# A change to a kernel

A Trainium2 kernel in Tile for eight cores. Each change is traced through the code before it is run; then its result is given, and at the end why.

## The inputs

From the reference program:

~~~python
D_MODEL = 1024
BATCH = 1
SEQ = 1024
DEPTH = 1
CHUNK = 64
SGU_BLOCK = 128
SGU_WIDTH = D_MODEL
SGU_GROUPS = 8
SGU_GROUP_DIM = SGU_WIDTH // SGU_GROUPS
RWKV_HEAD = 64
RWKV_WIDTH = D_MODEL
RWKV_HEADS = RWKV_WIDTH // RWKV_HEAD
DECAY_LORA = max(32, int(round(1.8 * D_MODEL ** 0.5 / 32)) * 32)
ICLR_LORA = max(32, int(round(1.8 * D_MODEL ** 0.5 / 32)) * 32)
GATE_LORA = max(32, int(round(0.6 * D_MODEL ** 0.8 / 32)) * 32)
D_FF = int(round(8 * D_MODEL / 3 / 128)) * 128
CONV_WIDTH = 3
LN_EPS = 1e-5
GN_EPS = 64e-5
ALPHA = (2.0 * DEPTH) ** 0.25
BETA = (8.0 * DEPTH) ** -0.25
SHIFT_W = 3 * RWKV_WIDTH + DECAY_LORA + ICLR_LORA + GATE_LORA
IN_COLS = 2 * SGU_WIDTH + SHIFT_W + 2 * D_MODEL
IN_SPLITS = [SGU_WIDTH, 2 * SGU_WIDTH, 2 * SGU_WIDTH + SHIFT_W]
RWKV_SPLITS = [RWKV_WIDTH, 2 * RWKV_WIDTH, 3 * RWKV_WIDTH, 3 * RWKV_WIDTH + DECAY_LORA,
               3 * RWKV_WIDTH + DECAY_LORA + ICLR_LORA]
_first_inputs = setup_float32
~~~

The reference program's inputs, by name, type and shape, before any split over the cores:

~~~text
x: bfloat16 [1, 1024, 1024]
ln_in_g: bfloat16 [1024]
ln_in_b: bfloat16 [1024]
w_in: bfloat16 [1, 1024, 7456]
b_gate: bfloat16 [1, 2048]
mu_shift: bfloat16 [1, 3360]
sgu_ln_g: bfloat16 [1, 1024]
sgu_ln_b: bfloat16 [1, 1024]
w_s: bfloat16 [1, 8, 128, 128]
b_s: bfloat16 [1, 8, 128]
w0: bfloat16 [1, 1024]
w2: bfloat16 [1, 64, 1024]
a0: bfloat16 [1, 1024]
a2: bfloat16 [1, 64, 1024]
g2: bfloat16 [1, 160, 1024]
k_k: bfloat16 [1, 1024]
k_a: bfloat16 [1, 1024]
r_k: bfloat16 [1, 16, 64]
lnx_g: bfloat16 [1, 1024]
lnx_b: bfloat16 [1, 1024]
w_o: bfloat16 [1, 1024, 1024]
ln1_g: bfloat16 [1, 1024]
ln1_b: bfloat16 [1, 1024]
w_up: bfloat16 [1, 1024, 5376]
conv_w: bfloat16 [1, 3, 2688]
conv_b: bfloat16 [1, 2688]
w_down: bfloat16 [1, 2688, 1024]
ln2_g: bfloat16 [1, 1024]
ln2_b: bfloat16 [1, 1024]
~~~

## The kernel

This version passes the check below.

~~~python
import numpy as np
import ml_dtypes
from concourse import mybir
import concourse.bass as bass
from concourse.libnrt import PhysicalAddress
from concourse.replica_groups import get_dma_mask_from_physical, logical_to_physical_core_id
F32 = mybir.dt.float32
BF = mybir.dt.bfloat16
AF = mybir.ActivationFunctionType
ALU = mybir.AluOpType
ALPHA = 2.0 ** 0.25
LN_EPS = 1e-5
GN_EPS = 64e-5
CDEC = 0.6065306597126334
ALL8 = ("core_a", "core_b", "hbm")
NF = 21
DFF = 2688
def input_shard_spec():
    s = {k: (None, ALL8) for k in ("sgu_ln_g", "sgu_ln_b", "w0", "a0", "k_k", "k_a", "lnx_g", "lnx_b")}
    s.update({k: (None, None, ALL8) for k in ("w2", "a2", "g2")})
    s["w_s"] = (None, ALL8, None, None)
    s["b_s"] = (None, ALL8, None)
    s["r_k"] = (None, ALL8, None)
    s["x"] = (None, ALL8, None)
    return s
def _tables():
    i = np.arange(128)
    p, t = i[:, None], i[None, :]
    same = (p // 64) == (t // 64)
    s64, t64 = p % 64, np.arange(64)[None, :]
    cols = [
        s64 < t64, s64 <= t64,
        s64 == t64,
        same,
        (s64 == t64) - 1.0 / 64,
    ]
    for l in range(6):
        cols.append((s64 == t64) | (((s64 >> (l + 1)) == (t64 >> (l + 1))) & (((s64 >> l) & 1) == 0) & (((t64 >> l) & 1) == 1)))
    cols.append((s64 == t64) | (((s64 >> 1) == (t64 >> 1)) & ((s64 & 1) == 1) & ((t64 & 1) == 0)))
    cols = [np.broadcast_to(np.asarray(c, dtype=np.float32), (128, c.shape[1])) for c in cols]
    return np.ascontiguousarray(np.concatenate(cols, 1)).astype(ml_dtypes.bfloat16)
def kernel(tc, ins, outs):
    nc = tc.nc
    out = outs[0]
    V, A, G, P, S = nc.vector, nc.scalar, nc.gpsimd, nc.tensor, nc.sync
    groups = [list(range(8))]
    def load(o, i):
        return S.dma_start(out=o, in_=i if isinstance(i, bass.AP) else i[tuple(slice(None) for _ in i.shape)])
    import contextlib
    import itertools
    es = contextlib.ExitStack()
    with es:
        es.enter_context(tc.manual_schedule(engines={mybir.EngineType.Pool, mybir.EngineType.SP}))
        cst = es.enter_context(tc.sbuf_pool(name="cst", bufs=1))
        pj = es.enter_context(tc.psum_pool(name="pj", bufs=2))
        pr = es.enter_context(tc.psum_pool(name="pr", bufs=4))
        pz = es.enter_context(tc.psum_pool(name="pz", bufs=2))
        late = es.enter_context(tc.sbuf_pool(name="late", bufs=1))
        ph1 = contextlib.ExitStack()
        wts = ph1.enter_context(tc.sbuf_pool(name="wts", bufs=1))
        per = ph1.enter_context(tc.sbuf_pool(name="per", bufs=1))
        tmp = ph1.enter_context(tc.sbuf_pool(name="tmp", bufs=2))
        def PJ(dt=F32, shape=(128, 512)):
            return pj.tile(list(shape), dt, name="pjt", tag="pj")
        def PR(dt=F32, shape=(128, 512)):
            return pr.tile(list(shape), dt, name="prt", tag="pr")
        def PZ(shape=(128, 64)):
            return pz.tile(list(shape), F32, name="pzt", tag="pz")
        x2 = ins["x"][0]
        pA = cst.tile([128, 128], BF, name="pA")
        pB = cst.tile([128, 128], BF, name="pB")
        pC = cst.tile([128, 128], BF, name="pC")
        pD = cst.tile([128, 128], BF, name="pD")
        for t in (pA, pD, pC, pB):
            V.memset(t[:], 0.0)
        ident = cst.tile([128, 128], BF, name="ident")
        G.memset(ident[:], 0.0)
        G.affine_select(out=ident[:], in_=ident[:], pattern=[[1, 128]], compare_op=ALU.not_equal, fill=1.0, base=0, channel_multiplier=-1)
        cmask = cst.tile([128, 512], BF, name="cmask")
        G.memset(cmask[:], 1.0)
        G.memset(cmask[:].rearrange("p (n t) -> p n t", t=64)[:, :, 0:1], 0.0)
        nhalf = cst.tile([128, 16], F32, name="nhalf")
        G.memset(nhalf[:], -0.5)
        epsl = cst.tile([128, 1], F32, name="epsl")
        G.memset(epsl[:], LN_EPS)
        table = cst.tile([128, 1], F32, name="table")
        G.memset(table[:], 1.0)
        epsc = cst.tile([128, 1], F32, name="epsc")
        G.memset(epsc[:], GN_EPS)
        ones1 = cst.tile([128, 128], BF, name="ones1")
        G.memset(ones1[:], 1.0)
        wi = ins["w_in"][0].rearrange("(k p) c -> p k c", p=128)
        wp = {}
        wA = late.tile([128, 8, 768], BF, name="wA")
        wAf = wA[:].rearrange("p k c -> p (k c)")
        def part(o, n):
            return wAf[:, o:o + 8 * n].rearrange("p (k c) -> p k c", k=8)
        wpl = {"k": part(2304, 128), "r": part(3328, 128), "v": part(4352, 128)}
        def load_w(nm, base):
            t = wpl[nm] if nm in wpl else wts.tile([128, 8, 128], BF, name="w_" + nm)
            load(t[:], wi[:, :, bass.ds(pid_s * 128 + base, 128)])
            wp[nm] = t
        xo = tmp.tile([128, 1024], BF, name="xo", tag="big", bufs=12)
        for q in range(2):
            A.dma_start(out=xo[:, q * 512:(q + 1) * 512], in_=x2[:, q * 512:(q + 1) * 512])
        A.dma_start(out=pD[0:8, :], in_=ins["ln_in_g"].rearrange("(a b) -> a b", a=8))
        A.dma_start(out=pD[8:16, :], in_=ins["ln_in_b"].rearrange("(a b) -> a b", a=8))
        wlora = part(0, 288)
        LOFF = 2048 + 3072
        load(wlora[:], wi[:, :, LOFF:LOFF + 288])
        load(pA[3:5, :], ins["mu_shift"][0, 3072:3328].rearrange("(s c) -> s c", s=2))
        load(pA[5:6, 0:32], ins["mu_shift"][:, 3328:3360])
        pid_s = S.partition_id()
        load(pA[0:3, :], ins["mu_shift"][0, 0:3072].rearrange("(s c) -> s c", s=3)[:, bass.ds(pid_s * 128, 128)])
        A.dma_start(out=pA[6:7, :], in_=ins["a0"][:, :])
        A.dma_start(out=pA[7:8, :], in_=ins["k_k"][:, :])
        A.dma_start(out=pA[8:9, :], in_=ins["k_a"][:, :])
        A.dma_start(out=pA[9:10, :], in_=ins["w0"][:, :])
        load_w("k", 2048 + 1024)
        load_w("r", 2048)
        def gate_write(ap, dep):
            A.activation(ap, dep, AF.Copy)
        pcol = cst.tile([128, 64], F32, name="pcol")
        pcd = cst.tile([128, 16], F32, name="pcd")
        pcb = cst.tile([128, 84], F32, name="pcb")
        dv = cst.tile([128, 16], F32, name="dv")
        C = lambda i: pcol[:, i:i + 1]
        D = lambda i: dv[:, i:i + 1]
        def cols(dst, src, lo, hi):
            ps = PR(BF, (128, 128))
            P.transpose(ps[:], src[:], ident[:])
            V.tensor_copy(dst[:, lo:hi], ps[:, lo:hi])
            return ps
        def ln_piece(st, src, q, w=256):
            for i in range(q, q + (2 if w == 512 else 1)):
                V.bn_stats(st[:, i, :], src[:, i * 256:(i + 1) * 256])
        def ln_done(st, n, pool, pfx, sqrt=True):
            mv_ = pool.tile([128, 2], F32, name=pfx + "mv")
            V.bn_aggr(mv_[:], st[:].rearrange("p a b -> p (a b)"))
            rs = pool.tile([128, 1], F32, name=pfx + "rs")
            if sqrt:
                A.activation(rs[:], mv_[:, 1:2], AF.Sqrt, bias=epsl[:])
                V.reciprocal(rs[:], rs[:])
            else:
                V.tensor_scalar_add(rs[:], mv_[:, 1:2], LN_EPS)
                G.tensor_tensor(rs[:], rs[:], nhalf[:, 0:1], op=ALU.pow)
            return mv_, rs
        def ln_stats(src, pool, pfx):
            st = pool.tile([128, 2, 6], F32, name=pfx + "st")
            for q in range(2):
                V.bn_stats(st[:, q, :], src[:, q * 512:(q + 1) * 512])
            return ln_done(st, 2, pool, pfx, False)
        xg = [per.tile([128, 9, 4, 128], BF, name="xg%d" % q) for q in range(2)]
        for q in range(2):
            G.memset(xg[q][:, 0, :, 127:128], 0.0)
        lg0 = per.tile([128, 8, 128], BF, name="lg0")
        lg1 = per.tile([128, 8, 256], BF, name="lg1")
        rst = per.tile([128, 8, 48], F32, name="rst")
        mk = cst.tile([128, 8, 128], BF, name="mk")
        cc = ph1.enter_context(tc.collective(replica_groups=groups, shared_outs=[xg[0][:, 1:9], xg[1][:, 1:9], lg0[:], lg1[:], rst[:], mk[:]], sems=6))
        xs = [tmp.tile([128, 4, 128], BF, name="xs%d" % q, tag="s", bufs=13) for q in range(2)]
        xn = per.tile([128, 1024], BF, name="xn")
        cols(pcd, pD, 0, 16)
        mvo, rso = ln_stats(xo[:], per, "lo")
        for q in range(2):
            V.tensor_scalar(xn[:, q * 512:(q + 1) * 512], xo[:, q * 512:(q + 1) * 512], mvo[:, 0:1], rso[:], op0=ALU.subtract, op1=ALU.mult)
            ps = [PR(BF, (128, 256)) for _ in range(2)]
            for k4 in range(4):
                k = q * 4 + k4
                P.transpose(ps[k4 % 2][:, k4 // 2 * 128:(k4 // 2 + 1) * 128], xn[:, k * 128:(k + 1) * 128], ident[:])
            for k4 in range(4):
                k = q * 4 + k4
                src = ps[k4 % 2][:, k4 // 2 * 128:(k4 // 2 + 1) * 128]
                if k % 2 == 0:
                    A.activation(xs[q][:, k4, :], src, AF.Identity, scale=pcd[:, k:k + 1], bias=pcd[:, 8 + k:9 + k])
                else:
                    V.tensor_scalar(xs[q][:, k4, :], src, pcd[:, k:k + 1], pcd[:, 8 + k:9 + k], op0=ALU.mult, op1=ALU.add)
        incs = [cc.remote_dma_broadcast_einops(xg[q][:, 1:9].rearrange("p r k t -> p r (k t)"), xs[q][:].rearrange("p k t -> p (k t)"), remote_sem=cc.sems[q], repeat="R p f -> S p R f") for q in range(2)]
        for q in range(2):
            cc.wait_inc(cc.sems[q], incs[q], acquire=[xg[q][:, 1:9]])
        gate_write(wpl["v"][:, 0, 0:1], xs[1][:, 3, 0:1])
        load_w("v", 2048 + 2048)
        tab = cst.tile([128, 832], BF, name="tab")
        load(tab[:], nc.inline_tensor(_tables(), name="tabs"))
        w2p = cst.tile([128, 128], BF, name="w2p")
        a2p = cst.tile([128, 128], BF, name="a2p")
        V.memset(w2p[64:128, :], 0.0)
        V.memset(a2p[0:64, :], 0.0)
        load(w2p[0:64, :], ins["w2"][0])
        load(a2p[64:128, :], ins["a2"][0])
        g2a = cst.tile([128, 128], BF, name="g2a")
        g2b = cst.tile([32, 128], BF, name="g2b")
        load(g2a[:], ins["g2"][0, 0:128, :])
        load(g2b[:], ins["g2"][0, 128:160, :])
        load(pC[9:10, :], ins["r_k"].rearrange("a h c -> a (h c)"))
        load(pC[10:11, :], ins["lnx_g"])
        load(pC[11:12, :], ins["lnx_b"])
        load(pC[12:14, :], ins["b_gate"][0].rearrange("(s c) -> s c", s=2)[:, bass.ds(pid_s * 128, 128)])
        load(pC[14:15, :], ins["sgu_ln_g"])
        load(pC[33:41, :], ins["ln1_g"].rearrange("o (a b) -> (o a) b", a=8))
        load(pC[41:49, :], ins["ln1_b"].rearrange("o (a b) -> (o a) b", a=8))
        wsr = cst.tile([128, 128], BF, name="wsr")
        load(wsr[:], ins["w_s"][0, 0])
        sgb = cst.tile([128, 128], BF, name="sgb")
        load(sgb[:], ins["sgu_ln_b"][:, :].broadcast_to([128, 128]))
        bsr = cst.tile([1, 128], BF, name="bsr")
        load(bsr[:], ins["b_s"][0])
        load(pB[0:63, :], ins["conv_w"][0].rearrange("w (a b) -> (w a) b", b=128))
        load(pB[63:84, :], ins["conv_b"].rearrange("o (a b) -> (o a) b", b=128))
        def load_bc(dst, nm):
            src = ins[nm].rearrange("(o c) -> o c", o=1) if len(ins[nm].shape) == 1 else ins[nm][:, :]
            load(dst, src.broadcast_to([128, 1024]))
        wo = late.tile([128, 8, 1024], BF, name="wo")
        wur = ins["w_up"][0].rearrange("(k p) c -> p k c", p=128)
        wdr = ins["w_down"][0].rearrange("(f p) c -> p f c", p=128)
        wor = ins["w_o"][0].rearrange("(k p) c -> p k c", p=128)
        wupt = {}
        FCH = 3
        def load_up(pool, c, hv, dep=None):
            t = pool.tile([128, 8, FCH * 128], BF, name="wup%d_%d" % (c, hv))
            if dep is not None:
                G.tensor_copy(t[:, :, 0:1], dep)
            o = hv * DFF + c * FCH * 128
            for q in range(2):
                load(t[:, q * 4:(q + 1) * 4, :], wur[:, q * 4:(q + 1) * 4, o:o + FCH * 128])
            for j in range(FCH):
                wupt[(hv, c * FCH + j)] = (t, j)
        def load_up4():
            for hv in (1, 0):
                o = hv * DFF + 4 * FCH * 128
                t = wA[:, :, hv * 384:(hv + 1) * 384]
                for q in range(2):
                    load(t[:, q * 4:(q + 1) * 4, :], wur[:, q * 4:(q + 1) * 4, o:o + FCH * 128])
                for j in range(FCH):
                    wupt[(hv, 4 * FCH + j)] = (t, j)
        def late_w(dep):
            t = wts.tile([128, 8, 128], BF, name="w_sv")
            G.tensor_copy(t[:, :, 0:1], dep)
            load(t[:], wi[:, :, bass.ds(pid_s * 128 + 1024, 128)])
            wp["sv"] = t
            load_w("gb", 2048 + 3360 + 1024)
            load_w("u", 0)
            load_w("ga", 2048 + 3360)
        def prefetch():
            for q in range(4):
                load(wo[:, q * 2:(q + 1) * 2, :], wor[:, q * 2:(q + 1) * 2, :])
            for c in range(4):
                load_up(late, c, 1)
                load_up(late, c, 0)
            load_up4()
        msk = tab[:, 0:128].rearrange("p (e t) -> p e t", e=2)
        id64 = tab[:, 128:192]
        bone = tab[:, 192:320]
        cmat = tab[:, 320:384]
        moff = tab[:, 384:768].rearrange("p (l t) -> p l t", l=6)
        moff0t = tab[:, 768:832]
        def cols_A():
            ps = cols(pcol, pA, 0, 9)
            V.tensor_scalar(dv[:, 12:13], ps[:, 9:10], 0.5, None, op0=ALU.mult)
            V.tensor_scalar(dv[:, 0:6], pcol[:, 0:6], -1.0, 1.0, op0=ALU.mult, op1=ALU.add)
            V.tensor_scalar(dv[:, 6:7], C(6), 0.5, None, op0=ALU.mult)
            V.tensor_scalar(dv[:, 7:8], C(8), 0.5, None, op0=ALU.mult)
            V.tensor_scalar(dv[:, 8:9], C(8), -0.5, 1.0, op0=ALU.mult, op1=ALU.add)
        def cols_C():
            cols(pcol, pC, 9, 49)
            V.tensor_scalar(dv[:, 9:11], pcol[:, 12:14], 0.5, None, op0=ALU.mult)
            V.tensor_scalar(dv[:, 11:12], C(14), 0.5, None, op0=ALU.mult)
            cols(pcb, pB, 0, 84)
        T5 = 512
        NS = 13
        def proj(w, hf, m=128):
            ps = PJ()
            for k in range(8):
                P.matmul(ps[0:m, :], lhsT=w(k), rhs=xg[k // 4][:, 1 + hf * 4:5 + hf * 4, k % 4, :], start=k == 0, stop=k == 7)
            return ps
        def proj_g(w, hf):
            ps = PJ()
            for k in range(8):
                P.matmul(ps[:], lhsT=w(k), rhs=xg[k // 4][:, 1 + hf * 4:5 + hf * 4, k % 4, :], start=k == 0, stop=k == 7)
                if k % 2 and k < 7:
                    yield
            return ps
        last = {}
        bonr = pA
        def shift_mix(nm, w, i, hf, m=128):
            ps = proj(w, hf, m)
            o = tmp.tile([128, T5], BF, name="mx_" + nm)
            A.activation(o[0:m, :], ps[0:m, :], AF.Identity, scale=dv[0:m, i:i + 1])
            V.scalar_tensor_tensor(o[0:m, 1:T5], ps[0:m, 0:T5 - 1], pcol[0:m, i:i + 1], o[0:m, 1:T5], op0=ALU.mult, op1=ALU.add)
            if hf == 0:
                lt = per.tile([128, 1], F32, name="lt_" + nm)
                V.tensor_scalar(lt[0:m, :], ps[0:m, T5 - 1:T5], pcol[0:m, i:i + 1], None, op0=ALU.mult)
                last[nm] = lt
            else:
                V.tensor_tensor(o[0:m, 0:1], o[0:m, 0:1], last[nm][0:m, :], op=ALU.add)
            return o
        def c3(t):
            return t.rearrange("p (n t) -> p n t", t=64)
        def blk2(ps, n, lhs, rhs, start=True, stop=True):
            for h in range(2):
                sl = slice(64 * h, 64 * h + 64)
                P.matmul(ps(sl), lhsT=lhs(sl), rhs=rhs(sl), start=start, stop=stop, tile_position=(64 * h, 64 * h))
        Zt = per.tile([128, 17, 64], BF, name="Zt")
        V.memset(Zt[:, 0, :], 0.0)
        sgv = per.tile([128, 8, 128], BF, name="sgv")
        stv = per.tile([128, 8, 6], F32, name="stv")
        mixT = per.tile([128, 1024], BF, name="mixT")
        lo = per.tile([128, 3, 128], BF, name="lo")
        pid_d = V.partition_id()
        LC = ((0, 128), (128, 128), (256, 32))
        def lora_own():
            ps = PJ()
            V.memset(ps[:, 258:387], 0.0)
            for j, (c0, m) in enumerate(LC):
                for k in range(8):
                    P.matmul(ps[0:m, j * 129 + 1:j * 129 + 129], lhsT=wlora[:, k, c0:c0 + m], rhs=xs[k // 4][:, k % 4, :], start=k == 0, stop=k == 7)
            warm = PR()
            for _ in range(9):
                P.matmul(warm[:], lhsT=ident[:], rhs=xn[:, 0:512], start=True, stop=True)
            xpv = per.tile([128, 8], BF, name="xpv")
            for q in range(2):
                V.tensor_copy(xpv[:, q * 4:(q + 1) * 4], xg[q][:, bass.ds(pid_d, 1), :, 127].rearrange("p o k -> p (o k)"))
            for j, (c0, m) in enumerate(LC):
                for k in range(8):
                    P.matmul(ps[0:m, j * 129:j * 129 + 1], lhsT=wlora[:, k, c0:c0 + m], rhs=xpv[:, k:k + 1], start=k == 0, stop=k == 7)
            ts = []
            for j in range(3):
                t = tmp.tile([128, 128], BF, name="lt%d" % j, tag="s", bufs=NS)
                V.tensor_scalar(t[:], ps[:, j * 129 + 1:j * 129 + 129], dv[:, 3 + j:4 + j], None, op0=ALU.mult)
                V.scalar_tensor_tensor(t[:], ps[:, j * 129:j * 129 + 128], pcol[:, 3 + j:4 + j], t[:], op0=ALU.mult, op1=ALU.add)
                if j == 0:
                    A.activation(lo[0:64, 0, :], t[0:64, :], AF.Tanh)
                    V.tensor_copy(lo[64:128, 0, :], t[64:128, :])
                else:
                    A.activation(t[:], t[:], AF.Tanh, scale=0.5)
                    V.tensor_scalar(lo[:, j, :], t[:], 0.25, 0.25, op0=ALU.mult, op1=ALU.add)
            inc0 = cc.remote_dma_broadcast_einops(lg0[:], lo[:, 0, :], remote_sem=cc.sems[2], repeat="R p f -> S p R f")
            inc1 = cc.remote_dma_broadcast_einops(lg1[:], lo[:, 1:3, :].rearrange("p a b -> p (a b)"), remote_sem=cc.sems[3], repeat="R p f -> S p R f")
            cc.wait_inc(cc.sems[2], inc0, acquire=[lg0[:]])
            cc.wait_inc(cc.sems[3], inc1, acquire=[lg1[:]])
        def bc_t(ap, n=8, w=64):
            return ap.unsqueeze(1).broadcast_to([128, n, w])
        def bc_n(ap, n=8, w=64):
            return ap.unsqueeze(2).broadcast_to([128, n, w])
        mixed = {}
        def rkv_proj(hf):
            for nm, i in (("k", 1), ("r", 0), ("v", 2)):
                mixed[nm, hf] = shift_mix(nm, lambda k: wp[nm][:, k, :], i, hf)
                yield
        def lgs(hf, j, m=128):
            if j == 0:
                return lg0[0:m, hf * 4:(hf + 1) * 4, :]
            return lg1[0:m, hf * 4:(hf + 1) * 4, (j - 1) * 128:j * 128]
        add_, mul_, khs = {}, {}, {}
        def fill(hf):
            if hf == 0:
                V.tensor_scalar(bonr[:], bone, C(9), None, op0=ALU.mult)
            rkr = tmp.tile([128, T5], BF, name="rkr", tag="s", bufs=NS)
            G.tensor_tensor(rkr[:], mixed["r", hf][:], khs[hf][:], op=ALU.mult)
            pgb = yield from proj_g(lambda k: wp["gb"][:, k, :], hf)
            tgb = tmp.tile([128, T5], BF, name="tgb", tag="s", bufs=NS)
            A.activation(tgb[:], pgb[:], AF.Tanh, scale=0.5, bias=D(10))
            yield
            psg = PJ()
            P.matmul(psg[:], lhsT=g2a[:], rhs=lgs(hf, 1), start=True, stop=False)
            P.matmul(psg[:], lhsT=g2b[:], rhs=lgs(hf, 2, 32), start=False, stop=True)
            gg = tmp.tile([128, T5], BF, name="gg", tag="s", bufs=NS)
            V.scalar_tensor_tensor(gg[:], tgb[:], 1.0, psg[:], op0=ALU.add, op1=ALU.mult)
            mul_[hf] = tmp.tile([128, T5], BF, name="mul")
            V.tensor_scalar(mul_[hf][:], gg[:], C(10), None, op0=ALU.mult)
            yield
            psb = PJ()
            P.matmul(psb[:], lhsT=bonr[:], rhs=rkr[:], start=True, stop=True)
            bn = tmp.tile([128, T5], BF, name="bn")
            V.tensor_tensor(bn[:], mixed["v", hf][:], psb[:], op=ALU.mult)
            V.scalar_tensor_tensor(bn[:], bn[:], C(11), gg[:], op0=ALU.add, op1=ALU.mult)
            yield
            pu = yield from proj_g(lambda k: wp["u"][:, k, :], hf)
            ug = tmp.tile([128, T5], BF, name="ug", tag="s", bufs=NS)
            A.activation(ug[:], pu[:], AF.Gelu)
            yield
            pga = yield from proj_g(lambda k: wp["ga"][:, k, :], hf)
            tga = tmp.tile([128, T5], BF, name="tga", tag="s", bufs=NS)
            A.activation(tga[:], pga[:], AF.Tanh, scale=0.5, bias=D(9))
            yield
            while "norm" not in front:
                yield
            V.scalar_tensor_tensor(ug[:], tga[:], 1.0, ug[:], op0=ALU.add, op1=ALU.mult)
            psz = PJ()
            for b in range(4):
                blk = hf * 4 + b
                P.matmul(psz[:, b * 128:(b + 1) * 128], lhsT=sgv[:, blk, :], rhs=wsT[:], start=True, stop=True)
            zz = tmp.tile([128, T5], BF, name="zz")
            V.scalar_tensor_tensor(zz[:].rearrange("p (b t) -> p b t", b=4), psz[:].rearrange("p (b t) -> p b t", b=4), D(11),
                                   Cz[:].unsqueeze(1).broadcast_to([128, 4, 128]), op0=ALU.mult, op1=ALU.add)
            yield
            V.tensor_tensor(zz[:], zz[:], ug[:], op=ALU.mult)
            V.tensor_tensor(zz[:], zz[:], bn[:], op=ALU.add)
            add_[hf] = zz
        def last_on(eng):
            return next(i for i in reversed(nc.cur_bb.bb.instructions) if i.engine == eng)
        def last_pe():
            return last_on(mybir.EngineType.PE)
        E_DVE, E_ACT = mybir.EngineType.DVE, mybir.EngineType.Activation
        def warm_up(n, after=True, rhs=None):
            with tc.issue_after(last_pe()) if after else contextlib.nullcontext():
                ps = PR()
                for _ in range(n):
                    P.matmul(ps[:], lhsT=ident[:], rhs=wo[:, 0, 0:512] if rhs is None else rhs, start=True, stop=True)
        kst = {}
        zdone = {0}
        def tok(src, rhs, nm):
            ps = PR()
            for n in range(8):
                blk2(lambda s: ps[s, n * 64:(n + 1) * 64], n, lambda s: src(s, n), lambda s: rhs[s, :])
            return ps
        def key_stage(hf):
            kx = mixed["k", hf]
            kr = tmp.tile([128, T5], BF, name="kr", tag="s", bufs=NS)
            V.tensor_scalar(kr[:], kx[:], C(7), None, op0=ALU.mult)
            krs[hf] = kr
            sq = tmp.tile([128, T5], BF, name="sq", tag="s", bufs=NS)
            V.tensor_tensor(sq[:], kr[:], kr[:], op=ALU.mult)
            yield
            pss = PZ()
            for n in range(8):
                blk2(lambda s: pss[s, n:n + 1], n, lambda s: sq[s, n * 64:(n + 1) * 64], lambda s: ones1[s, 0:1])
            gam = tmp.tile([128, 8], F32, name="gam")
            V.tensor_scalar(gam[:], pss[:, 0:8], 1e-24, None, op0=ALU.max)
            V.reciprocal(gam[:], gam[:])
            gn = tmp.tile([128, 8], BF, name="gn")
            V.tensor_scalar(gn[:], gam[:], -1.0, None, op0=ALU.mult)
            mg = tmp.tile([128, 8, 2, 64], BF, name="mg", tag="big", bufs=12)
            for e in range(2):
                G.tensor_tensor(mg[:, :, e, :], bc_t(msk[:, e, :]), bc_n(gn[:]), op=ALU.mult)
            yield
            vx = mixed["v", hf]
            Vt = tmp.tile([128, 8, 64], BF, name="Vt")
            ps = tok(lambda s, n: vx[s, n * 64:(n + 1) * 64], cmat, "v")
            A.activation(Vt[:], c3(ps[:]), AF.Copy)
            kst[hf] = (kr, gn, mg, Vt)
            yield
        front = {}
        pro, kfs, krs = {}, {}, {}
        side_done = {}
        def prologue(hf):
            psz = PR()
            P.matmul(psz[:], lhsT=w2p[:], rhs=lgs(hf, 0), start=True, stop=True)
            th = tmp.tile([128, T5], F32, name="th", bufs=1)
            A.activation(th[:], psz[:], AF.Tanh, scale=0.5, bias=D(12))
            psa = PR()
            P.matmul(psa[:], lhsT=a2p[:], rhs=lgs(hf, 0), start=True, stop=True)
            tha = tmp.tile([128, T5], BF, name="tha", tag="s", bufs=NS)
            A.activation(tha[:], psa[:], AF.Tanh, scale=0.5, bias=D(6))
            V.tensor_scalar(th[:], th[:], 1.0, -0.5 * CDEC, op0=ALU.add, op1=ALU.mult)
            cu = tmp.tile([128, T5], F32, name="cu", bufs=1)
            V.tensor_tensor_scan(cu[:], cmask[:], th[:], 0.0, op0=ALU.mult, op1=ALU.add)
            ic = tmp.tile([128, T5], BF, name="ic", tag="s", bufs=NS)
            G.tensor_scalar(ic[:], tha[:], 0.5, 0.5, op0=ALU.mult, op1=ALU.add)
            kf = tmp.tile([128, T5], BF, name="kf", tag="s", bufs=NS)
            G.tensor_scalar(kf[:], tha[:], D(7), D(8), op0=ALU.mult, op1=ALU.add)
            kfs[hf] = kf
            yield
            yield
            rx = mixed["r", hf]
            kr = krs[hf]
            E1 = tmp.tile([128, 8, 66], BF, name="E1")
            V.memset(E1[:, :, 1:2], 1.0)
            E2 = tmp.tile([128, T5], BF, name="E2")
            PC = tmp.tile([128, 8], F32, name="PC")
            be = tmp.tile([128, T5], BF, name="be")
            V.tensor_tensor(be[:], kr[:], ic[:], op=ALU.mult)
            A.activation(E1[:, :, 2:66], c3(cu[:]), AF.Exp)
            A.activation(E2[:], cu[:], AF.Exp, scale=-1.0)
            yield
            A.activation(PC[:], c3(cu[:])[:, :, 63], AF.Exp)
            AR = tmp.tile([128, 8, 2, 64], BF, name="AR", tag="big", bufs=12)
            V.tensor_tensor(AR[:, :, 0, :], c3(kr[:]), E1[:, :, 1:65], op=ALU.mult)
            V.tensor_tensor(AR[:, :, 1, :], c3(rx[:]), E1[:, :, 2:66], op=ALU.mult)
            V.tensor_tensor(be[:], be[:], E2[:], op=ALU.mult)
            yield
            kh = tmp.tile([128, T5], BF, name="kh")
            khs[hf] = kh
            kt = tmp.tile([128, T5], BF, name="kt")
            NA = tmp.tile([128, 8, 2, 64], BF, name="NA", tag="big", bufs=12)
            Rr = tmp.tile([128, 8, 128], BF, name="Rr", tag="big", bufs=12)
            Bt = tmp.tile([128, 8, 64], BF, name="Bt")
            Kt = tmp.tile([128, 8, 64], BF, name="Kt")
            pro[hf] = (PC, AR, be, kh, kt, E2, NA, Rr, Bt, Kt)
        def pair(dst, st_, AR, mask):
            for q in range(2):
                ps = PR()
                for n4 in range(4):
                    n = q * 4 + n4
                    blk2(lambda s: ps[s, n4 * 128:(n4 + 1) * 128], n, lambda s: st_[s, n * 64:(n + 1) * 64], lambda s: AR[s, n, :, :])
                V.tensor_tensor(dst[:, q * 4:(q + 1) * 4].rearrange("p n e t -> p n (e t)"), ps[:].rearrange("p (n e) -> p n e", n=4), mask(q), op=ALU.mult)
        def side(hf):
            while hf not in pro:
                yield
            PC, AR, be, kh, kt, E2, NA, Rr, Bt, Kt = pro[hf]
            kr, gn, mg, Vt = kst[hf]
            kx = mixed["k", hf]
            kf = kfs[hf]
            V.tensor_tensor(kh[:], kx[:], kf[:], op=ALU.mult)
            V.tensor_tensor(kt[:], kh[:], E2[:], op=ALU.mult)
            yield
            ps = tok(lambda s, n: AR[s, n, 0, :], id64, "a")
            A.activation(Rr[:, :, 0:64], c3(ps[:]), AF.Copy)
            yield
            pair(NA, kt, AR, lambda q: tab[:, 0:128].unsqueeze(1).broadcast_to([128, 4, 128]))
            yield
            ps = tok(lambda s, n: be[s, n * 64:(n + 1) * 64], id64, "b")
            V.tensor_tensor(Bt[:], c3(ps[:]), bc_n(gn[:]), op=ALU.mult)
            yield
            ps = tok(lambda s, n: kt[s, n * 64:(n + 1) * 64], id64, "k")
            A.activation(Kt[:], c3(ps[:]), AF.Copy)
            yield
            ps = PR()
            for n in range(8):
                blk2(lambda s: ps[s, n * 64:(n + 1) * 64], n, lambda s: NA[s, n, 0, :], lambda s: Vt[s, n, :])
            A.activation(Rr[:, :, 64:128], c3(ps[:]), AF.Copy)
            side_done[hf] = True
        def rwkv_half(hf):
            t0 = hf * T5
            PC, AR, be, kh, kt, E2, NA, Rr, Bt, Kt = pro[hf]
            kr, gn, mg, Vt = kst[hf]
            QA = tmp.tile([128, 8, 2, 64], BF, name="QA", tag="big", bufs=12)
            pair(QA, be, AR, lambda q: mg[:, q * 4:(q + 1) * 4].rearrange("p n e t -> p n (e t)"))
            V.tensor_tensor(QA[:, :, 0, :], QA[:, :, 0, :], bc_t(id64), op=ALU.add)
            yield
            L = tmp.tile([128, 8, 64], BF, name="L")
            ps = tok(lambda s, n: QA[s, n, 0, :], id64, "l")
            A.activation(L[:], c3(ps[:]), AF.Copy)
            Tt = tmp.tile([128, 8, 64], BF, name="Tt0", tag="s", bufs=NS)
            V.tensor_tensor(Tt[:], QA[:, :, 0, :], bc_t(moff[:, 0, :]), op=ALU.mult)
            yield
            Tm = tmp.tile([128, 8, 64], BF, name="Tm0", tag="s", bufs=NS)
            V.tensor_tensor(Tm[:], L[:], bc_t(moff0t), op=ALU.mult)
            for l in range(1, 6):
                yield
                W = tmp.tile([128, 8, 64], BF, name="W%d" % (l % 2), tag="s", bufs=NS)
                ps = PR()
                for n in range(8):
                    blk2(lambda s: ps[s, n * 64:(n + 1) * 64], n, lambda s: L[s, n, :], lambda s: Tt[s, n, :])
                V.tensor_tensor(W[:], c3(ps[:]), bc_t(moff[:, l, :]), op=ALU.mult)
                yield
                Tt2 = tmp.tile([128, 8, 64], BF, name="Tt%d" % (l % 2), tag="s", bufs=NS)
                ps = PR()
                for n in range(8):
                    o_ = lambda s: ps[s, n * 64:(n + 1) * 64]
                    blk2(o_, n, lambda s: Tm[s, n, :], lambda s: W[s, n, :])
                A.activation(Tt2[:], c3(ps[:]), AF.Copy)
                if l < 5:
                    Tm2 = tmp.tile([128, 8, 64], BF, name="Tm%d" % (l % 2), tag="s", bufs=NS)
                    ps = PR()
                    for n in range(8):
                        o_ = lambda s: ps[s, n * 64:(n + 1) * 64]
                        blk2(o_, n, lambda s: W[s, n, :], lambda s: Tm[s, n, :])
                    A.activation(Tm2[:], c3(ps[:]), AF.Copy)
                    Tm = Tm2
                Tt = Tt2
            while hf not in side_done:
                yield
            yield
            X = tmp.tile([128, 8, 128], BF, name="X", tag="big", bufs=12)
            for q in range(2):
                ps = PR()
                for n4 in range(4):
                    n = q * 4 + n4
                    blk2(lambda s: ps[s, n4 * 128:(n4 + 1) * 128], n, lambda s: Tt[s, n, :], lambda s: Rr[s, n, :])
                A.activation(X[:, q * 4:(q + 1) * 4, :], ps[:].rearrange("p (n e) -> p n e", n=4), AF.Copy)
            yield
            MT = tmp.tile([128, 8, 64], BF, name="MT")
            ps = PR()
            for n in range(8):
                o_ = lambda s: ps[s, n * 64:(n + 1) * 64]
                blk2(o_, n, lambda s: X[s, n, 0:64], lambda s: Bt[s, n, :], True, False)
                blk2(o_, n, lambda s: id64[s, :], lambda s: id64[s, :], False, True)
            A.activation(MT[:], c3(ps[:]), AF.Copy)
            yield
            RA = tmp.tile([128, 8, 64], BF, name="RA")
            ps = PR()
            for n in range(8):
                blk2(lambda s: ps[s, n * 64:(n + 1) * 64], n, lambda s: X[s, n, 0:64], lambda s: QA[s, n, 1, :])
            V.tensor_tensor(RA[:], c3(ps[:]), AR[:, :, 1, :], op=ALU.add)
            yield
            def outputs(n0, n1):
                w_, tl = (n1 - n0) * 64, slice(t0 + n0 * 64, t0 + n1 * 64)
                hs_ = slice(n0 * 64, n1 * 64)
                psy = PR()
                for n in range(n0, n1):
                    o_ = lambda s: psy[s, (n - n0) * 64:(n - n0 + 1) * 64]
                    blk2(o_, n, lambda s: X[s, n, 64:128], lambda s: QA[s, n, 1, :], True, False)
                    blk2(o_, n, lambda s: Vt[s, n, :], lambda s: NA[s, n, 1, :], False, False)
                    blk2(o_, n, lambda s: Zt[s, hf * 8 + n, :], lambda s: RA[s, n, :], False, True)
                y = tmp.tile([128, T5], BF, name="y", tag="s", bufs=NS)
                A.activation(y[:, 0:w_], psy[:, 0:w_], AF.Copy)
                yield
                if n0:
                    warm_up(2, False)
                ysq = tmp.tile([128, T5], BF, name="ysq", tag="s", bufs=NS)
                V.tensor_tensor(ysq[:, 0:w_], y[:, 0:w_], y[:, 0:w_], op=ALU.mult)
                psv = PZ()
                for n in range(n1 - n0):
                    blk2(lambda s: psv[s, n:n + 1], n, lambda s: ysq[s, n * 64:(n + 1) * 64], lambda s: ones1[s, 0:1])
                rsd = tmp.tile([128, 8], F32, name="rsd")
                r_ = rsd[:, 0:n1 - n0]
                if hf == 0:
                    V.tensor_scalar(r_, psv[:, 0:n1 - n0], 1.0 / 64, GN_EPS, op0=ALU.mult, op1=ALU.add)
                    G.tensor_tensor(r_, r_, nhalf[:, 0:n1 - n0], op=ALU.pow)
                    yield
                    yield
                else:
                    while "fills" not in front:
                        yield
                    A.activation(r_, psv[:, 0:n1 - n0], AF.Sqrt, scale=1.0 / 64, bias=epsc[:])
                    V.reciprocal(r_, r_)
                V.tensor_tensor(y[:, 0:w_], y[:, 0:w_], mul_[hf][:, hs_], op=ALU.mult)
                Dg = tmp.tile([128, 8, 64], BF, name="Dg", tag="s", bufs=NS)
                V.tensor_tensor(Dg[:, 0:n1 - n0, :], bc_t(id64, n1 - n0), bc_n(r_, n1 - n0), op=ALU.mult)
                if n0:
                    warm_up(2, False)
                yield
                psr = PR()
                P.matmul(psr[:, 0:w_], lhsT=bone, rhs=Dg[:, 0:n1 - n0, :].rearrange("p a b -> p (a b)"), start=True, stop=True)
                V.tensor_tensor(y[:, 0:w_], y[:, 0:w_], psr[:, 0:w_], op=ALU.mult)
                while hf not in add_:
                    yield
                V.tensor_tensor(mixT[:, tl], y[:, 0:w_], add_[hf][:, hs_], op=ALU.add)
                if n0:
                    warm_up(7, False)
            early = None
            for n in range(8):
                g = hf * 8 + n
                if g == 15:
                    break
                while g not in zdone:
                    yield
                ps = PZ()
                o_ = lambda s: ps[s, 0:64]
                blk2(o_, n, lambda s: Bt[s, n, :], lambda s: X[s, n, 64:128], True, False)
                blk2(o_, n, lambda s: Kt[s, n, :], lambda s: Vt[s, n, :], False, False)
                blk2(o_, n, lambda s: MT[s, n, :], lambda s: Zt[s, g, :], False, True)
                V.tensor_scalar(Zt[:, g + 1, :], ps[:, 0:64], PC[:, n:n + 1], None, op0=ALU.mult)
                zdone.add(g + 1)
                if hf == 1 and n == 4:
                    early = outputs(0, 5)
                if early is not None:
                    next(early, None)
                yield
            if early is None:
                yield from outputs(0, 8)
            else:
                yield from itertools.zip_longest(early, outputs(5, 8))
        def sgu_v(hf):
            ps = PJ()
            for b in range(4):
                blk = hf * 4 + b
                for k in range(8):
                    P.matmul(ps[:, b * 128:(b + 1) * 128], lhsT=xg[k // 4][:, 1 + blk, k % 4, :], rhs=wp["sv"][:, k, :], start=k == 0, stop=k == 7)
                if b < 3:
                    yield
            yield
            while 1 not in pro:
                yield
            A.activation(sgv[:, hf * 4:(hf + 1) * 4, :].rearrange("p a b -> p (a b)"), ps[:], AF.Gelu)
            for b in range(4):
                V.bn_stats(stv[:, hf * 4 + b, :], sgv[:, hf * 4 + b, :])
        wsT = per.tile([128, 128], BF, name="wsT")
        Cz = per.tile([128, 128], F32, name="Cz")
        def sgu_consts():
            ps = PR(BF, (128, 128))
            P.transpose(ps[:], wsr[:], ident[:])
            V.tensor_copy(wsT[:], ps[:])
            V.memset(wsT[64:128, 0:64], 0.0)
            yield
            ps = PR(F32, (128, 128))
            P.matmul(ps[:], lhsT=sgb[:], rhs=wsT[:], start=True, stop=False)
            P.matmul(ps[:], lhsT=ones1[0:1, :], rhs=bsr[:], start=False, stop=True)
            V.tensor_scalar(Cz[:], ps[:], 0.5, None, op0=ALU.mult)
        cols_A()
        lora_own()
        late_w(lg1[:, :, 0:1])
        rk0, rk1, pr0, ks0 = rkv_proj(0), rkv_proj(1), prologue(0), key_stage(0)
        next(rk0)
        next(ks0)
        next(rk0)
        next(pr0)
        with tc.issue_after(last_pe()):
            next(rk0)
            lp0 = last_pe()
            next(ks0)
        with tc.issue_after(last_on(E_ACT)):
            for _ in pr0:
                pass
        for _ in ks0:
            pass
        ra = rwkv_half(0)
        for _ in range(2):
            next(ra)
        with tc.issue_after(lp0):
            for _ in rk1:
                pass
        def half1():
            yield from key_stage(1)
            yield from prologue(1)
            yield
            yield from rwkv_half(1)
        lnb0 = [tmp.tile([128, 1024], BF, name="lnb0", tag="big", bufs=12) for _ in range(2)]
        load_bc(lnb0[0][:], "ln_in_g")
        load_bc(lnb0[1][:], "ln_in_b")
        prefetch()
        xa = cst.tile([128, 1024], F32, name="xa")
        def sgu_front():
            cols_C()
            cz_ = sgu_consts()
            next(cz_)
            v0, v1 = sgu_v(0), sgu_v(1)
            for v_ in (v0, v1):
                for _ in range(4):
                    next(v_)
                    yield
            yield from cz_
            yield from v0
            yield
            yield from v1
            inc = cc.remote_dma_broadcast_einops(rst[:], stv[:].rearrange("p a b -> p (a b)"), remote_sem=cc.sems[4], repeat="R p f -> S p R f")
            cc.wait_inc(cc.sems[4], inc, acquire=[rst[:]])
            front["done"] = True
            yield
            yield
        mvv = per.tile([128, 8, 2], F32, name="mvv")
        rsv = per.tile([128, 8], F32, name="rsv")
        def sgu_stats():
            while "done" not in front:
                yield
            for _ in range(4):
                yield
            with tc.issue_after(last_on(E_DVE)):
                for b in range(8):
                    V.bn_aggr(mvv[:, b, :], rst[:, :, b * 6:(b + 1) * 6])
            V.tensor_scalar(rsv[:], mvv[:, :, 1], LN_EPS, None, op0=ALU.add)
            G.tensor_tensor(rsv[:], rsv[:], nhalf[:, 0:8], op=ALU.pow)
            nmr = per.tile([128, 8], F32, name="nmr")
            G.tensor_tensor(nmr[:], mvv[:, :, 0], rsv[:], op=ALU.mult)
            G.tensor_scalar(nmr[:], nmr[:], -1.0, None, op0=ALU.mult)
            for blk in range(8):
                if blk % 2 == 0:
                    yield
                if blk in (1, 3):
                    A.activation(sgv[:, blk, :], sgv[:, blk, :], AF.Identity, scale=rsv[:, blk:blk + 1], bias=nmr[:, blk:blk + 1])
                    continue
                G.tensor_scalar(sgv[:, blk, :], sgv[:, blk, :], mvv[:, blk, 0:1], rsv[:, blk:blk + 1], op0=ALU.subtract, op1=ALU.mult)
            front["norm"] = True
        def run(mains, filler, first):
            live = list(mains)
            fl = filler
            rnd = 0
            while live or fl is not None:
                for g_ in list(live) or [half_1]:
                    if g_ in live and next(g_, live) is live:
                        live.remove(g_)
                    if fl is not None and rnd >= first:
                        for _ in range(quota(rnd, g_, live)):
                            if fl is not None and next(fl, live) is live:
                                fl = None
                rnd += 1
        def fills():
            yield from sgu_front()
            yield from fill(0)
            yield
            yield from fill(1)
            G.tensor_tensor(xa[:], xn[:], lnb0[0][:], op=ALU.mult)
            G.tensor_tensor(xa[:], xa[:], lnb0[1][:], op=ALU.add)
            lnw = per.tile([128, 1], F32, name="lnw")
            A.activation(lnw[:], epsc[:], AF.Sqrt)
            front["fills"] = True
        half_1 = half1()
        def quota(rnd, g_, live):
            if g_ is half_1:
                return 1 if ra in live else 2
            return 1 if g_ is ra and rnd >= 9 else 0
        with tc.manual_schedule(engines={mybir.EngineType.PE, mybir.EngineType.Activation}):
            run([ra, half_1, side(0), side(1), sgu_stats()], fills(), 0)
        inc = cc.remote_dma_broadcast_einops(mk[:], mixT[:].rearrange("p (s f) -> p s f", s=8), remote_sem=cc.sems[5], rearrange="R p s f -> s p R f")
        cc.wait_inc(cc.sems[5], inc, acquire=[mk[:]])
        ph1.close()
        per = es.enter_context(tc.sbuf_pool(name="per2", bufs=1, reuse_waits="tile"))
        load_up(per, 5, 1, mk[:, :, 0:1])
        load_up(per, 5, 0)
        wdn = per.tile([128, NF, 1024], BF, name="wdn")
        lnbc = per.tile([128, 4, 1024], BF, name="lnbc")
        tmp = es.enter_context(tc.sbuf_pool(name="tmp2", bufs=3))
        h1 = per.tile([128, 1024], F32, name="h1", tag="hh")
        l1st = per.tile([128, 4, 6], F32, name="l1st")
        for c0, w in ((0, 512), (512, 256), (768, 256)):
            ps = PR()
            for k in range(8):
                P.matmul(ps[:, 0:w], lhsT=mk[:, k, :], rhs=wo[:, k, c0:c0 + w], start=k == 0, stop=k == 7)
            V.scalar_tensor_tensor(h1[:, c0:c0 + w], xa[:, c0:c0 + w], ALPHA, ps[:, 0:w], op0=ALU.mult, op1=ALU.add)
            ln_piece(l1st, h1, c0 // 256, w)
        warm_up(8)
        mv1, rs1 = ln_done(l1st, 4, per, "l1")
        nb1 = per.tile([128, 1], F32, name="nb1")
        x1n = per.tile([128, 1024], BF, name="x1n")
        V.tensor_scalar(nb1[:], mv1[:, 0:1], rs1[:], -1.0, op0=ALU.mult, op1=ALU.mult)
        V.tensor_scalar(x1n[:, 0:512], h1[:, 0:512], mv1[:, 0:1], rs1[:], op0=ALU.subtract, op1=ALU.mult)
        A.activation(x1n[:, 512:1024], h1[:, 512:1024], AF.Identity, scale=rs1[:], bias=nb1[:])
        x1T = per.tile([128, 8, 130], BF, name="x1T")
        for q in range(2):
            ps = [PR(BF, (128, 256)) for _ in range(2)]
            for k4 in range(4):
                k = q * 4 + k4
                P.transpose(ps[k4 % 2][:, k4 // 2 * 128:(k4 // 2 + 1) * 128], x1n[:, k * 128:(k + 1) * 128], ident[:])
            for k4 in range(4):
                k = q * 4 + k4
                src = ps[k4 % 2][:, k4 // 2 * 128:(k4 // 2 + 1) * 128]
                if k % 2:
                    A.activation(x1T[:, k, 2:130], src, AF.Identity, scale=C(33 + k), bias=C(41 + k))
                else:
                    V.tensor_scalar(x1T[:, k, 2:130], src, C(33 + k), C(41 + k), op0=ALU.mult, op1=ALU.add)
        hs = per.tile([128, 16], BF, name="hs")
        V.tensor_copy(hs[:].rearrange("p (k t) -> p k t", k=8), x1T[:, :, 128:130])
        hr = per.tile([128, 9, 16], BF, name="hr")
        V.memset(hr[:, 0, :], 0.0)
        with tc.collective(replica_groups=groups, shared_outs=[hr[:, 1:9, :]], sems=1) as cc:
            (recv,) = cc.sems
            inc = cc.remote_dma_broadcast_einops(hr[:, 1:9, :], hs[:], remote_sem=recv, repeat="R p f -> S p R f")
            cc.wait_inc(recv, inc, acquire=[hr[:, 1:9, :]])
        pid_v = V.partition_id()
        V.tensor_copy(x1T[:, :, 0:2], hr[:, bass.ds(pid_v, 1), :].rearrange("p o (k t) -> p (o k) t", k=8))
        load_up(per, 6, 1, hr[:, 1:9, 0:1])
        load_up(per, 6, 0)
        for c in range(7):
            load(wdn[:, c * 3:(c + 1) * 3, :], wdr[:, c * 3:(c + 1) * 3, :])
        for i, nm in enumerate(("ln1_g", "ln1_b", "ln2_g", "ln2_b")):
            load_bc(lnbc[:, i, :], nm)
        yall = [per.tile([128, 8, w_], BF, name="yall%d" % q) for q, w_ in enumerate((256, 256, 512))]
        for t in yall:
            G.memset(t[:], 0.0)
        x1r = per.tile([128, 1024], F32, name="x1r")
        G.tensor_tensor(x1r[:], x1n[:], lnbc[:, 0, :], op=ALU.mult)
        G.tensor_tensor(x1r[:], x1r[:], lnbc[:, 1, :], op=ALU.add)
        vT = per.tile([128, NF, 128], BF, name="vT")
        hT = per.tile([128, NF, 128], BF, name="hT")
        W_ = lambda i, f: pcb[:, i * NF + f:i * NF + f + 1]
        def wsl(hv, f, k):
            t, j = wupt[(hv, f)]
            return t[:, k, j * 128:(j + 1) * 128]
        def val(f):
            ps = PJ(F32, (128, 128))
            for k in range(8):
                P.matmul(ps[:], lhsT=wsl(1, f, k), rhs=x1T[:, k, 2:130], start=k == 0, stop=k == 7)
            A.activation(vT[:, f, :], ps[:], AF.Copy)
        def gate(f):
            ps = PR(F32, (128, 130))
            for k in range(8):
                P.matmul(ps[:], lhsT=wsl(0, f, k), rhs=x1T[:, k, :], start=k == 0, stop=k == 7)
            t = tmp.tile([128, 128], F32, name="cv")
            A.activation(t[:], ps[:, 2:130], AF.Identity, scale=W_(2, f), bias=W_(3, f))
            V.scalar_tensor_tensor(t[:], ps[:, 1:129], W_(1, f), t[:], op0=ALU.mult, op1=ALU.add)
            V.scalar_tensor_tensor(t[:], ps[:, 0:128], W_(0, f), t[:], op0=ALU.mult, op1=ALU.add)
            ge = tmp.tile([128, 128], BF, name="ge")
            A.activation(ge[:], t[:], AF.Gelu)
            V.tensor_tensor(hT[:, f, :], ge[:], vT[:, f, :], op=ALU.mult)
        LEAD = 6
        for f in range(LEAD):
            val(f)
        for f in range(NF):
            gate(f)
            if f + LEAD < NF:
                val(f + LEAD)
        A.activation(table[:], table[:], AF.Sqrt)
        h2 = per.tile([128, 1024], F32, name="h2", tag="hh")
        l2st = per.tile([128, 4, 6], F32, name="l2st")
        lp = None
        for i, (c0, w) in enumerate(((0, 512), (512, 256), (768, 256))):
            ps = PZ((128, 512)) if i < 2 else PR()
            for f in range(NF):
                with tc.issue_after(lp) if i and f >= NF - 12 else contextlib.nullcontext():
                    P.matmul(ps[:, 0:w], lhsT=hT[:, f, :], rhs=wdn[:, f, c0:c0 + w], start=f == 0, stop=f == NF - 1)
            lp = last_pe()
            V.scalar_tensor_tensor(h2[:, c0:c0 + w], x1r[:, c0:c0 + w], ALPHA, ps[:, 0:w], op0=ALU.mult, op1=ALU.add)
            ln_piece(l2st, h2, c0 // 256, w)
        mv2, rs2 = ln_done(l2st, 4, per, "l2")
        yo = per.tile([128, 1024], BF, name="yo")
        halves = [slice(0, 256), slice(256, 512), slice(512, 1024)]
        nb2 = per.tile([128, 1], F32, name="nb2")
        V.tensor_scalar(nb2[:], mv2[:, 0:1], rs2[:], -1.0, op0=ALU.mult, op1=ALU.mult)
        c2 = halves[2]
        hn = per.tile([128, 512], BF, name="hn")
        A.activation(hn[:], h2[:, c2], AF.Identity, scale=rs2[:], bias=nb2[:])
        for i, cs in enumerate(halves[:2]):
            with tc.issue_after(last_on(E_DVE)) if i else contextlib.nullcontext():
                V.scalar_tensor_tensor(h2[:, cs], h2[:, cs], mv2[:, 0:1], lnbc[:, 2, cs], op0=ALU.subtract, op1=ALU.mult)
            V.scalar_tensor_tensor(yo[:, cs], h2[:, cs], rs2[:], lnbc[:, 3, cs], op0=ALU.mult, op1=ALU.add)
        V.tensor_tensor(hn[:], hn[:], lnbc[:, 2, c2], op=ALU.mult)
        V.tensor_tensor(yo[:, c2], hn[:], lnbc[:, 3, c2], op=ALU.add)
        with tc.collective(replica_groups=groups, shared_outs=[t[:] for t in yall], sems=3) as cc:
            for arm in tc.SwitchCoreId([mybir.EngineType.Pool], n=128):
                rank = arm.logical % 8
                home = arm.logical - rank
                to = logical_to_physical_core_id(home, arm.node_id_4)
                pa = PhysicalAddress.from_phys(to, node_id=arm.node_id_4)
                for q, cs in enumerate(halves):
                    cc.remote_dma(yall[q][:, rank, :], yo[:, cs], remote_sem=cc.sems[q], pid=pa.pnc, routing_id=pa.rid, dma_engine_mask=get_dma_mask_from_physical(arm.pa.phys, to))
                if rank == 0:
                    n_in = sum(get_dma_mask_from_physical(logical_to_physical_core_id(home + r, arm.node_id_4), to).bit_count() for r in range(8))
                    for q in range(3):
                        cc.wait_inc(cc.sems[q], n_in, acquire=[yall[q][:]])
        for q, cs in enumerate(halves):
            S.dma_start(out=out[0, :, cs].rearrange("(r p) f -> p r f", p=128), in_=yall[q][:])
~~~

## The check

Each version is built for the chip and then run in the instruction-level simulator with its race detector on. The run must end, and the outputs must be finite and agree with the reference within bounds. A version can fail by a data race, a semaphore race, a deadlock, NaN or inf, wrong values, a read of memory that it has not written, or a refusal by the build. The simulator fills memory that was never written with NaN and refuses most reads of bytes that still belong to an earlier tile. Tile gives a tile its slot at its first write; tiles of one tag take their slots in the order in which the code first writes them, while other ready work may be reordered; a deadlock over slots is found when the kernel is built. The race detector takes semaphore waits and drains, with what follows from them, as order. Queue order serves between TensorE's matmuls and transposes, except in the row-tile case below; on another engine it does not order a compute instruction's write after an earlier compute instruction's read, whatever the distance. It also counts as data races, when nothing orders them, two engines on one PSUM bank and 32-partition quadrant, reads included; two matmuls from different row tiles of one tiling mode into one bank and quadrant; and two Pool instructions in which different Q7 cores both read or both write the same 16 partitions, the cores being counted from each operand's start partition. A wait on an engine's compute instruction covers its earlier compute instructions. Most reads of SBUF or PSUM bytes last written under another tensor's name are refused, padding included.

## Change 1, to the kernel above

~~~diff
--- before.py
+++ after.py
@@ -382,19 +382,33 @@
             pga = yield from proj_g(lambda k: wp["ga"][:, k, :], hf)
             tga = tmp.tile([128, T5], BF, name="tga", tag="s", bufs=NS)
             A.activation(tga[:], pga[:], AF.Tanh, scale=0.5, bias=D(9))
+            if hf:
+                lnw = per.tile([128, 1], F32, name="lnw")
+                A.activation(lnw[:], epsc[:], AF.Sqrt)
+                front["fills"] = True
             yield
             while "norm" not in front:
                 yield
-            V.scalar_tensor_tensor(ug[:], tga[:], 1.0, ug[:], op0=ALU.add, op1=ALU.mult)
+            (G if hf else V).scalar_tensor_tensor(ug[:], tga[:], 1.0, ug[:], op0=ALU.add, op1=ALU.mult)
+            if hf:
+                with tc.issue_after(last_on(mybir.EngineType.Pool)):
+                    G.tensor_tensor(xa[:], xn[:], lnb0[0][:], op=ALU.mult)
+                    G.tensor_tensor(xa[:], xa[:], lnb0[1][:], op=ALU.add)
             psz = PJ()
             for b in range(4):
                 blk = hf * 4 + b
                 P.matmul(psz[:, b * 128:(b + 1) * 128], lhsT=sgv[:, blk, :], rhs=wsT[:], start=True, stop=True)
             zz = tmp.tile([128, T5], BF, name="zz")
+            if hf:
+                yield
+                yield
             V.scalar_tensor_tensor(zz[:].rearrange("p (b t) -> p b t", b=4), psz[:].rearrange("p (b t) -> p b t", b=4), D(11),
                                    Cz[:].unsqueeze(1).broadcast_to([128, 4, 128]), op0=ALU.mult, op1=ALU.add)
             yield
             V.tensor_tensor(zz[:], zz[:], ug[:], op=ALU.mult)
+            if hf:
+                yield
+                yield
             V.tensor_tensor(zz[:], zz[:], bn[:], op=ALU.add)
             add_[hf] = zz
         def last_on(eng):
@@ -626,7 +640,7 @@
                 V.tensor_tensor(y[:, 0:w_], y[:, 0:w_], psr[:, 0:w_], op=ALU.mult)
                 while hf not in add_:
                     yield
-                V.tensor_tensor(mixT[:, tl], y[:, 0:w_], add_[hf][:, hs_], op=ALU.add)
+                (V if hf else G).tensor_tensor(mixT[:, tl], y[:, 0:w_], add_[hf][:, hs_], op=ALU.add)
                 if n0:
                     warm_up(7, False)
             early = None
@@ -645,13 +659,13 @@
                 zdone.add(g + 1)
                 if hf == 1 and n == 4:
                     early = outputs(0, 5)
-                if early is not None:
+                if early is not None and n < 6:
                     next(early, None)
                 yield
             if early is None:
                 yield from outputs(0, 8)
             else:
-                yield from itertools.zip_longest(early, outputs(5, 8))
+                yield from itertools.zip_longest(outputs(5, 8), early)
         def sgu_v(hf):
             ps = PJ()
             for b in range(4):
@@ -770,11 +784,6 @@
             yield from fill(0)
             yield
             yield from fill(1)
-            G.tensor_tensor(xa[:], xn[:], lnb0[0][:], op=ALU.mult)
-            G.tensor_tensor(xa[:], xa[:], lnb0[1][:], op=ALU.add)
-            lnw = per.tile([128, 1], F32, name="lnw")
-            A.activation(lnw[:], epsc[:], AF.Sqrt)
-            front["fills"] = True
         half_1 = half1()
         def quota(rnd, g_, live):
             if g_ is half_1:
~~~

### Trace

1. The diff in order.
 - `fill`, `hf == 1`: the `lnw` tile, its `Sqrt` activation and `front["fills"] = True` move to just after `tga`.
 - `fill`: the `ug` update goes to Pool for `hf == 1`; the two `xa` products follow it on Pool under `issue_after`.
 - `fill`, `hf == 1`: two yields after `zz` is named (`psz` in tag "pj" is pending) and two more before the last `zz` add.
 - `outputs`: the `mixT` add goes to Pool for `hf == 0`.
 - `rwkv_half`: `early` is advanced only while `n < 6`, and the closing `zip_longest` takes `outputs(5, 8)` first.
 - `fills`: the moved lines go.

2. The flag. Can `outputs` of half 1 now run ahead of something it looks up? After `while "fills" not in front` it uses `mul_[hf]` and later `add_[hf]`. `mul_[1]` is set in `fill(1)` at the `gg` stage, three projections or products before `tga`, so it exists when the flag appears. `add_[1]` is guarded by its own loop `while hf not in add_: yield`. No missing key. The activation writes `lnw` from `epsc`, which Pool memset at the start; `per` still names the first pool, because the rebinding to "per2" comes after `run`. Later `Exp`, `Tanh` or `Gelu` calls would only cause a table switch. Closed.

3. `(G if hf else V).scalar_tensor_tensor(ug[:], tga[:], 1.0, ug[:], ...)`. The operands are bf16 SBUF tiles `[128, 512]`, partitions from 0, with an immediate scalar. The Trainium skill forbids Pool PSUM operands, and none is here. Whether this opcode exists on Pool is not stated by the skill; the printed code shows `tensor_tensor`, `tensor_scalar` and `tensor_copy` there. This stays as a build risk without evidence for it. For data: ACT writes `tga` and `ug`, Pool rewrites `ug` in place, VectorE reads it in `zz*ug`. All three are ordinary tile accesses, so waits are generated. In place, each Q7 core reads and writes its own 16 partitions.

4. `xa` on Pool. `last_on(mybir.EngineType.Pool)` finds the `ug` instruction just traced, so the added edges point backwards on a queue that is already in program order. `xn` was written by VectorE at the front, `lnb0` by `load_bc` before `run`. The second product reads `xa` as the first wrote it, on the same partitions and hence the same cores. The reader of `xa` is the `h1` update after `ph1.close()`, later in the program. `xn` and `lnb0` are read before the close. The "big" slots of `lnb0` are freed earlier than before, which cannot lengthen a slot wait.

5. Does `psz` held over the new yields starve tag "pj" (2 slots)? In `fill(1)` the previous user, `pga`, was read by the `tga` activation before `psz` is written. While `psz` waits, other generators run: `half_1` uses `PR` and `PZ`; `sgu_v`, `rkv_proj` and `fill(0)` are exhausted. So one "pj" slot is live. `zz` has its own tag with 2 slots: `zz` of half 0 and half 1 fill both and no third is made. `zz` is first written after the yields, by VectorE.

6. `outputs` of half 1. First `early` trip at `n == 4`: `psy`, `y`, copy. Second at `n == 5`: `ysq`, `psv = PZ()`, 5 columns of matmuls, `rsd`, then either the wait on "fills" or the `Sqrt`. At `n == 6` it is not advanced; the chain takes another `PZ` for `ps`, reads it into `Zt` and frees it. At `n == 7`, `g == 15` breaks. Live "pz": `psv` of `early` plus `ps`, two of two.
 Then `outputs(5, 8)` goes first: trip 1 makes `psy` and `y`; trip 2 makes its own `psv`. If `early` is still at the flag, two `psv` are live and the chain is over, so two of two again. `fill` uses no `PZ`. `rsd` has 2 slots: the half 0 tile is done, so the two halves fit.

7. Does the swap read something too early? `outputs(5, 8)` reads `Zt[s, 8 + n]` for n 5 to 7, slots 13, 14, 15. Slot 15 is written at `n == 6` (`g + 1 = 15`). All are in the program before the call. Columns: `early` writes `mixT` 512 to 831, the other 832 to 1023, disjoint. Both finish before `run` returns, since `zip_longest` exhausts both.

8. Tag "s", 13 slots. Late live set: from `fill(1)` `rkr`, `tgb`, `gg`, `ug`, `tga`, at most 5; from two `outputs` calls `y`, `ysq`, `Dg` each, at most 6; that is 11 even when none is freed. The triangular solve tiles have been read by then, as the second half's `X` precedes `outputs`. During the earlier overlap the yields in `fill(0)` and the solve are unchanged. No cycle appears.

9. Python progress. While `outputs` yields on "fills" or `add_`, `half_1` stays in `live` and `quota` gives the filler 1 or 2 trips per round. The filler's only loop is on "norm", set by `sgu_stats`, itself in `mains`. The extra four yields only cost rounds.

10. `G.tensor_tensor(mixT[:, 0:512], ...)` for half 0. `y` comes from VectorE after the `psr` product, `add_[0]` from VectorE, both in SBUF. Pool in program order could stall here, so is it waiting on something behind itself? Its producers all precede it in the program: the `nhalf` power for `rsd` is an earlier Pool instruction, `psr` and `y` follow from that, and `add_[0]` is guarded by the loop `while hf not in add_: yield`. No cycle. The slots of `y` and `zz` are freed by Pool now; the third `zz` never comes and tag "s" has room.

11. Readers of `mixT`: the broadcast into `mk`. The source was written wholly by VectorE; half of it is now Pool's. The skill warns that consecutive Pool instructions are no barrier between cores, so queue order alone would not serve if the broadcast is issued from Pool. The tile dependency is recorded on the `mixT` access and a DMA is a separate logical processor from the Pool engine, so a completion wait is due. `cc.remote_dma_broadcast_einops` internals are not printed, but it takes `mixT` as a tracked tile just as the earlier sources written by VectorE and ACT. Closed on the printed lines.

12. Weighing. No added operand touches PSUM on Pool, bank use stays within the slots, and every moved reader has its producer earlier. The remaining doubts are Pool's acceptance of `scalar_tensor_tensor` and the Pool-written broadcast source. The riskiest new access is the Pool write to `mixT`, closed by its tracked read in the broadcast before `cc.wait_inc(cc.sems[5], ...)`. The forecast is a pass.

Verdict before the run: it passes the check (chance of passing: 77 in 100).

### Result

The version was refused by the build.

~~~text
ValueError: I-1986: Engine Pool is invalid for TensorScalarPtr instruction. Must be DVE. A scalar_tensor_tensor runs only on the Vector engine (DVE), and the compiler refuses the program. Use nc.vector.scalar_tensor_tensor
~~~

## Trying a fix

Step 3 left this open. I-1986 names Pool and `TensorScalarPtr`; `(G if hf else V).scalar_tensor_tensor(ug[:], ...)` picks Pool at `hf == 1`. Pool needs supported opcodes: `tensor_scalar` and `tensor_tensor`, both printed there, keep this work off VectorE. Every other printed `scalar_tensor_tensor` is called on `V`.

~~~diff
--- before.py
+++ after.py
@@ -390,5 +390,9 @@
             while "norm" not in front:
                 yield
-            (G if hf else V).scalar_tensor_tensor(ug[:], tga[:], 1.0, ug[:], op0=ALU.add, op1=ALU.mult)
+            if hf:
+                G.tensor_scalar(tga[:], tga[:], 1.0, None, op0=ALU.add)
+                G.tensor_tensor(ug[:], tga[:], ug[:], op=ALU.mult)
+            else:
+                V.scalar_tensor_tensor(ug[:], tga[:], 1.0, ug[:], op0=ALU.add, op1=ALU.mult)
             if hf:
                 with tc.issue_after(last_on(mybir.EngineType.Pool)):
~~~

Pool receives only a `tensor_scalar` and a `tensor_tensor` for `ug`, so I-1986 has no cause left. Both run in place on all 128 partitions, so each core meets only its own 16, and no tile is added. The new risk is one bf16 rounding of `tga + 1` in half 1, small beside the existing bf16 steps. A second fault hidden by the build refusal, in the yields or the Pool write to `mixT`, weighs more, but the slot counts hold. Chance of passing: 82 in 100.

The patched version passed the check.

The pass confirms that the opcode on Pool was the only fault the check found: the replacement pair builds, and the moved products, yields and Pool `mixT` add run clean within bounds. The patch cures the fault, the patched version not having been run on a chip. It gives up only the fused form in half 1, at the price of one bf16 rounding of `tga + 1`. No other printed line needs mending.

## Why change 1 failed

The rule that decides the case comes from the builder: a scalar-tensor-tensor instruction is accepted on the Vector engine alone. Opcode and engine decide it, whatever the data, shape or order. Before the change every such call in the kernel was on `V`, in `fill` for both halves too. The refusal happens while the program is being built.

On a chip. The build refuses this version, so no program exists and nothing reaches a chip.

The trace in hindsight. Step 3 visited the right line and stopped short. It checked operands, dtype and partitions, noted that the printed code shows `tensor_tensor`, `tensor_scalar` and `tensor_copy` on Pool, and then left the opcode as "a build risk without evidence for it". There was a sign to weigh: every `scalar_tensor_tensor` of the passing kernel is on `V`, while much of its other elementwise work is on `G`. Freedom from the PSUM ban says nothing about the opcode. Step 12 named the doubt again, yet ranked the Pool write to `mixT` as the riskiest access and forecast a pass.

Step 9 is wrong that the filler's only loop is on "norm": `sgu_v`, which `fills` also runs, loops on `while 1 not in pro`. That does no harm, since `prologue(1)` in `half_1` sets `pro[1]` without waiting for the filler. The patched version keeps the four yields, the `zip_longest` order and the Pool `mixT` add, so the checks of steps 5 to 11 ended on the right side.

To carry over. When a change moves an instruction to another engine, check first that the opcode itself exists there, apart from its operands and memory; `scalar_tensor_tensor` is accepted on the Vector engine only. An opcode that the passing code never issues on the new engine is an open risk to be weighed, not a closed one.
